# Order of the ScalarE work at the end of the first input-projection pass: weight rounding of units 6 to 8 against the q/k norm steps

A Trainium2 kernel in raw Bass, reviewed for correctness before it was run.

## The reference

~~~python
import math
import jax
import jax.numpy as jnp
from jax import lax
import numpy as np
D_MODEL = 1024
BATCH = 1
SEQ = 1024
DEPTH = 2
DEC_BATCH = 8
DEC_SEQ = 1
PAST_LEN = 1024
PAGE_SIZE = 128
HEAD_DIM = 64
N_HEADS_EVEN = D_MODEL // HEAD_DIM
HEADS_A = N_HEADS_EVEN // 2
HEADS_B = N_HEADS_EVEN - HEADS_A
D_A = HEADS_A * HEAD_DIM
D_B = HEADS_B * HEAD_DIM
D_MIX_EVEN = D_A + D_B
P_EVEN = 3 * D_A + HEADS_A + 3 * D_B
SCALE = HEAD_DIM ** -0.5
ROPE_DIM = HEAD_DIM // 4
ROPE_THETA = 500000.0
Q_BLOCK = 128
DILATIONS = (1, 4, 16)
DIL_BAND = 128
WIN_MAX = DIL_BAND * max(DILATIONS)
CHUNK = 128
D_C = D_MODEL
C_GROUPS = 8
C_GROUP_DIM = D_C // C_GROUPS
D_FF = -(-8 * D_MODEL // (3 * 256)) * 256
N_EVEN = (DEPTH + 1) // 2
N_ODD = DEPTH // 2
NORM_EPS = 1e-6
kernel_name = 'fox_dilated_gmlp_hybrid_step'
def rms_norm(x, g):
    xf = x.astype(jnp.float32)
    y = xf * lax.rsqrt(jnp.mean(xf * xf, axis=-1, keepdims=True) + NORM_EPS)
    return (y * g.astype(jnp.float32)).astype(x.dtype)
def layer_norm(x, g, b):
    xf = x.astype(jnp.float32)
    xc = xf - jnp.mean(xf, axis=-1, keepdims=True)
    y = xc * lax.rsqrt(jnp.mean(xc * xc, axis=-1, keepdims=True) + NORM_EPS)
    return (y * g.astype(jnp.float32) + b.astype(jnp.float32)).astype(x.dtype)
def partial_rope(x, pos):
    half = ROPE_DIM // 2
    inv_freq = ROPE_THETA ** (-jnp.arange(0, ROPE_DIM, 2, dtype=jnp.float32) / ROPE_DIM)
    ang = pos.astype(jnp.float32)[:, None] * inv_freq[None, :]
    cos = jnp.cos(ang)[:, None, :]
    sin = jnp.sin(ang)[:, None, :]
    xr = x[..., :ROPE_DIM].astype(jnp.float32)
    x1, x2 = xr[..., :half], xr[..., half:]
    rot = jnp.concatenate([x1 * cos - x2 * sin, x2 * cos + x1 * sin], axis=-1).astype(x.dtype)
    return jnp.concatenate([rot, x[..., ROPE_DIM:]], axis=-1)
def even_project(h, pos, w_in, b_f, g_qa, g_ka, g_qb, g_kb):
    n, t, _ = h.shape
    z = h @ w_in
    ob = 3 * D_A + HEADS_A
    heads = lambda u, nh: u.reshape(n, t, nh, HEAD_DIM)
    qa = rms_norm(heads(z[..., 0:D_A], HEADS_A), g_qa)
    ka = rms_norm(heads(z[..., D_A:2 * D_A], HEADS_A), g_ka)
    va = heads(z[..., 2 * D_A:3 * D_A], HEADS_A)
    logf = jax.nn.log_sigmoid(z[..., 3 * D_A:ob].astype(jnp.float32) + b_f.astype(jnp.float32))
    qb = partial_rope(rms_norm(heads(z[..., ob:ob + D_B], HEADS_B), g_qb), pos)
    kb = partial_rope(rms_norm(heads(z[..., ob + D_B:ob + 2 * D_B], HEADS_B), g_kb), pos)
    vb = heads(z[..., ob + 2 * D_B:ob + 3 * D_B], HEADS_B)
    return qa, ka, va, logf, qb, kb, vb
def fox_block(q, c_q, pos_q, k, v, c_k, pos_k):
    s = jnp.einsum('nqhe,nkhe->nhqk', q, k, preferred_element_type=jnp.float32) * SCALE
    s = s + (jnp.swapaxes(c_q, 1, 2)[..., :, None] - jnp.swapaxes(c_k, 1, 2)[..., None, :])
    s = jnp.where(pos_k[None, :] <= pos_q[:, None], s, -jnp.inf)
    p = jax.nn.softmax(s, axis=-1)
    return jnp.einsum('nhqk,nkhe->nqhe', p, v.astype(jnp.float32))
def fox_attention(q, k, v, c_q, c_k, pos_q, pos_k):
    n, t, h, e = q.shape
    if t <= Q_BLOCK or t % Q_BLOCK != 0:
        return fox_block(q, c_q, pos_q, k, v, c_k, pos_k)
    nb = t // Q_BLOCK
    qb = q.reshape(n, nb, Q_BLOCK, h, e).swapaxes(0, 1)
    cb = c_q.reshape(n, nb, Q_BLOCK, h).swapaxes(0, 1)
    pb = pos_q.reshape(nb, Q_BLOCK)
    out = lax.map(lambda blk: fox_block(blk[0], blk[1], blk[2], k, v, c_k, pos_k), (qb, cb, pb))
    return out.swapaxes(0, 1).reshape(n, t, h, e)
def dilated_band_prompt(q, k, v, dil):
    n, s_len, h, e = q.shape
    band = DIL_BAND
    L = s_len // dil
    nb = -(-L // band)
    Lp = nb * band
    def sub(t):
        t = t.reshape(n, L, dil, h, e).transpose(0, 2, 1, 3, 4)
        return jnp.pad(t, ((0, 0), (0, 0), (0, Lp - L), (0, 0), (0, 0)))
    def band_keys(t):
        tp = jnp.pad(t, ((0, 0), (0, 0), (band, 0), (0, 0), (0, 0)))
        prev = tp[:, :, :Lp].reshape(n, dil, nb, band, h, e)
        cur = t.reshape(n, dil, nb, band, h, e)
        return jnp.concatenate([prev, cur], axis=3)
    qs = sub(q).reshape(n, dil, nb, band, h, e)
    kb = band_keys(sub(k))
    vb = band_keys(sub(v))
    s = jnp.einsum('ngbqhe,ngbkhe->ngbhqk', qs, kb, preferred_element_type=jnp.float32) * SCALE
    qi = jnp.arange(band)[:, None]
    ki = jnp.arange(2 * band)[None, :]
    dist = qi + band - ki
    key_ok = (jnp.arange(nb)[:, None] * band - band + jnp.arange(2 * band)[None, :]) >= 0
    valid = ((dist >= 0) & (dist <= band))[None, :, :] & key_ok[:, None, :]
    s = jnp.where(valid[:, None, :, :], s, -jnp.inf)
    m = jnp.max(s, axis=-1, keepdims=True)
    ex = jnp.exp(s - m)
    l = jnp.sum(ex, axis=-1, keepdims=True)
    out = jnp.einsum('ngbhqk,ngbkhe->ngbqhe', ex / l, vb.astype(jnp.float32))
    lse = (m + jnp.log(l))[..., 0]
    out = out.reshape(n, dil, Lp, h, e)[:, :, :L].transpose(0, 2, 1, 3, 4).reshape(n, s_len, h, e)
    lse = lse.transpose(0, 1, 2, 4, 3).reshape(n, dil, Lp, h)[:, :, :L].transpose(0, 2, 1, 3).reshape(n, s_len, h)
    return out, lse
def dilated_mixture_prompt(q, k, v):
    outs, lses = [], []
    for dil in DILATIONS:
        o, l = dilated_band_prompt(q, k, v, dil)
        outs.append(o)
        lses.append(l)
    w = jax.nn.softmax(jnp.stack(lses, axis=0), axis=0)
    return jnp.sum(w[..., None] * jnp.stack(outs, axis=0), axis=0)
def dilated_mixture_decode(q, kc, vc, pos_q, first_pos):
    j = jnp.arange(DIL_BAND + 1, dtype=jnp.int32)
    dil = jnp.array(DILATIONS, dtype=jnp.int32)
    idx = (pos_q - first_pos)[:, None, None] - dil[None, :, None] * j[None, None, :]
    valid = idx >= 0
    idxc = jnp.maximum(idx, 0)
    kg = jnp.take(kc, idxc, axis=1)
    vg = jnp.take(vc, idxc, axis=1)
    s = jnp.einsum('nthe,ntpjhe->ntphj', q, kg, preferred_element_type=jnp.float32) * SCALE
    s = jnp.where(valid[None, :, :, None, :], s, -jnp.inf)
    m = jnp.max(s, axis=-1, keepdims=True)
    ex = jnp.exp(s - m)
    l = jnp.sum(ex, axis=-1, keepdims=True)
    o = jnp.einsum('ntphj,ntpjhe->ntphe', ex / l, vg.astype(jnp.float32))
    lse = (m + jnp.log(l))[..., 0]
    w = jax.nn.softmax(lse, axis=2)
    return jnp.sum(w[..., None] * o, axis=2)
def merge_heads(oa, ob, w_out, dtype):
    n, t = oa.shape[:2]
    o = jnp.concatenate([oa.reshape(n, t, D_A), ob.reshape(n, t, D_B)], axis=-1).astype(dtype)
    return o @ w_out
def even_prompt(h, pos, proj, w_out):
    qa, ka, va, logf, qb, kb, vb = even_project(h, pos, *proj)
    c = jnp.cumsum(logf, axis=1)
    oa = fox_attention(qa, ka, va, c, c, pos, pos)
    ob = dilated_mixture_prompt(qb, kb, vb)
    return merge_heads(oa, ob, w_out, h.dtype), ka, va, logf, kb, vb
def even_sample(h, pos, proj, w_out, cache_a_k, cache_a_v, cache_a_logf, state_b_k, state_b_v, page_table, li):
    n, t, _ = h.shape
    qa, ka, va, logf, qb, kb, vb = even_project(h, pos, *proj)
    ka_past = cache_a_k[li, page_table].reshape(n, PAST_LEN, HEADS_A, HEAD_DIM)
    va_past = cache_a_v[li, page_table].reshape(n, PAST_LEN, HEADS_A, HEAD_DIM)
    lf_past = cache_a_logf[li, page_table].reshape(n, PAST_LEN, HEADS_A)
    kc = jnp.concatenate([ka_past, ka], axis=1)
    vc = jnp.concatenate([va_past, va], axis=1)
    c = jnp.cumsum(jnp.concatenate([lf_past.astype(jnp.float32), logf], axis=1), axis=1)
    pos_k = jnp.arange(PAST_LEN + t, dtype=jnp.int32)
    oa = fox_attention(qa, kc, vc, c[:, PAST_LEN:], c, pos, pos_k)
    buf_len = state_b_k.shape[2]
    kbc = jnp.concatenate([state_b_k[li], kb], axis=1)
    vbc = jnp.concatenate([state_b_v[li], vb], axis=1)
    ob = dilated_mixture_decode(qb, kbc, vbc, pos, PAST_LEN - buf_len)
    return merge_heads(oa, ob, w_out, h.dtype), ka, va, logf, kb, vb
def chunk_mix(v, w_s, b_s):
    n, t, _ = v.shape
    tp = -(-t // CHUNK) * CHUNK
    vp = jnp.pad(v, ((0, 0), (0, tp - t), (0, 0))).reshape(n, tp // CHUNK, CHUNK, C_GROUPS, C_GROUP_DIM)
    mask = jnp.tril(jnp.ones((CHUNK, CHUNK), dtype=bool))
    w = jnp.where(mask[None], w_s, 0.0)
    o = jnp.einsum('gts,ncsgd->nctgd', w, vp) + jnp.swapaxes(b_s, 0, 1)[None, None, :, :, None]
    return o.reshape(n, tp, D_C)[:, :t]
def chunk_gmlp(h, w_in, g_v, b_v, w_s, b_s, w_out):
    z = jax.nn.gelu(h @ w_in, approximate=False)
    u, v = z[..., :D_C], z[..., D_C:]
    v = layer_norm(v, g_v, b_v)
    return (u * chunk_mix(v, w_s, b_s).astype(u.dtype)) @ w_out, v
def swiglu(h, w_gate_up, w_down):
    gu = h @ w_gate_up
    return (jax.nn.silu(gu[..., :D_FF]) * gu[..., D_FF:]) @ w_down
def setup_inputs(seed: int = 0) -> dict:
    key = jax.random.key(seed)
    ks = jax.random.split(key, 32)
    n_pages = PAST_LEN // PAGE_SIZE
    n_used = DEC_BATCH * n_pages
    n_phys = (5 * n_used + 3) // 4
    buf_len = min(WIN_MAX, PAST_LEN)
    nrm = lambda k, shape, scale: jax.random.normal(k, shape, jnp.float32) * scale
    gain = lambda k, shape: 1.0 + 0.02 * jax.random.normal(k, shape, jnp.float32)
    page_table = jax.random.permutation(ks[7], n_phys)[:n_used].reshape(DEC_BATCH, n_pages).astype(jnp.int32)
    return {
        'x_prompt': nrm(ks[0], (BATCH, SEQ, D_MODEL), 1.0),
        'x_sample': nrm(ks[1], (DEC_BATCH, DEC_SEQ, D_MODEL), 1.0),
        'cache_a_k': nrm(ks[2], (N_EVEN, n_phys, PAGE_SIZE, HEADS_A, HEAD_DIM), 1.0),
        'cache_a_v': nrm(ks[3], (N_EVEN, n_phys, PAGE_SIZE, HEADS_A, HEAD_DIM), 1.0),
        'cache_a_logf': jax.nn.log_sigmoid(nrm(ks[4], (N_EVEN, n_phys, PAGE_SIZE, HEADS_A), 1.0)),
        'state_b_k': nrm(ks[5], (N_EVEN, DEC_BATCH, buf_len, HEADS_B, HEAD_DIM), 1.0),
        'state_b_v': nrm(ks[6], (N_EVEN, DEC_BATCH, buf_len, HEADS_B, HEAD_DIM), 1.0),
        'page_table': page_table,
        'norm_mix': gain(ks[8], (DEPTH, D_MODEL)),
        'norm_ffn': gain(ks[9], (DEPTH, D_MODEL)),
        'w_in_even': nrm(ks[10], (N_EVEN, D_MODEL, P_EVEN), D_MODEL ** -0.5),
        'b_forget': nrm(ks[11], (N_EVEN, HEADS_A), 0.1),
        'g_q_a': gain(ks[12], (N_EVEN, HEAD_DIM)),
        'g_k_a': gain(ks[13], (N_EVEN, HEAD_DIM)),
        'g_q_b': gain(ks[14], (N_EVEN, HEAD_DIM)),
        'g_k_b': gain(ks[15], (N_EVEN, HEAD_DIM)),
        'w_out_even': nrm(ks[16], (N_EVEN, D_MIX_EVEN, D_MODEL), D_MIX_EVEN ** -0.5),
        'w_in_c': nrm(ks[17], (N_ODD, D_MODEL, 2 * D_C), D_MODEL ** -0.5),
        'g_v_c': gain(ks[18], (N_ODD, D_C)),
        'b_v_c': nrm(ks[19], (N_ODD, D_C), 0.02),
        'w_spatial': nrm(ks[20], (N_ODD, C_GROUPS, CHUNK, CHUNK), CHUNK ** -0.5),
        'b_spatial': nrm(ks[21], (N_ODD, C_GROUPS, CHUNK), 0.02),
        'w_out_c': nrm(ks[22], (N_ODD, D_C, D_MODEL), D_C ** -0.5),
        'w_gate_up': nrm(ks[23], (DEPTH, D_MODEL, 2 * D_FF), D_MODEL ** -0.5),
        'w_down': nrm(ks[24], (DEPTH, D_FF, D_MODEL), D_FF ** -0.5),
    }
def reference(x_prompt, x_sample, cache_a_k, cache_a_v, cache_a_logf, state_b_k, state_b_v, page_table,
              norm_mix, norm_ffn, w_in_even, b_forget, g_q_a, g_k_a, g_q_b, g_k_b, w_out_even,
              w_in_c, g_v_c, b_v_c, w_spatial, b_spatial, w_out_c, w_gate_up, w_down):
    pos_p = jnp.arange(SEQ, dtype=jnp.int32)
    pos_s = PAST_LEN + jnp.arange(DEC_SEQ, dtype=jnp.int32)
    keep = min(WIN_MAX, SEQ)
    ak_p, av_p, alf_p, bk_p, bv_p = [], [], [], [], []
    ak_s, av_s, alf_s, bk_s, bv_s = [], [], [], [], []
    cv_s = []
    xp, xs = x_prompt, x_sample
    for layer in range(DEPTH):
        hp = rms_norm(xp, norm_mix[layer])
        hs = rms_norm(xs, norm_mix[layer])
        li = layer // 2
        if layer % 2 == 0:
            proj = (w_in_even[li], b_forget[li], g_q_a[li], g_k_a[li], g_q_b[li], g_k_b[li])
            yp, ka, va, lf, kb, vb = even_prompt(hp, pos_p, proj, w_out_even[li])
            ak_p.append(ka)
            av_p.append(va)
            alf_p.append(lf)
            bk_p.append(kb[:, SEQ - keep:])
            bv_p.append(vb[:, SEQ - keep:])
            ys, ka, va, lf, kb, vb = even_sample(hs, pos_s, proj, w_out_even[li], cache_a_k, cache_a_v,
                                                 cache_a_logf, state_b_k, state_b_v, page_table, li)
            ak_s.append(ka)
            av_s.append(va)
            alf_s.append(lf)
            bk_s.append(kb)
            bv_s.append(vb)
        else:
            cpar = (w_in_c[li], g_v_c[li], b_v_c[li], w_spatial[li], b_spatial[li], w_out_c[li])
            yp, _ = chunk_gmlp(hp, *cpar)
            ys, v_rows = chunk_gmlp(hs, *cpar)
            cv_s.append(v_rows)
        xp = xp + yp
        xs = xs + ys
        xp = xp + swiglu(rms_norm(xp, norm_ffn[layer]), w_gate_up[layer], w_down[layer])
        xs = xs + swiglu(rms_norm(xs, norm_ffn[layer]), w_gate_up[layer], w_down[layer])
    return (xp, xs, jnp.stack(ak_p), jnp.stack(av_p), jnp.stack(alf_p), jnp.stack(bk_p), jnp.stack(bv_p),
            jnp.stack(ak_s), jnp.stack(av_s), jnp.stack(alf_s), jnp.stack(bk_s), jnp.stack(bv_s), jnp.stack(cv_s))
_drawn_inputs = setup_inputs
def setup_inputs(seed=0):
    import zlib
    import numpy as np
    out = dict(_drawn_inputs(seed))
    spreads = {}
    factors = {'norm_ffn': 2.827,
     'g_q_a': 8.0,
     'g_k_a': 2.805,
     'g_q_b': 8.0,
     'g_k_b': 2.977,
     'g_v_c': 8.677,
     'b_v_c': 8.387,
     'b_spatial': 19.863}
    for name, (base, spread) in spreads.items():
        noise = np.random.default_rng([zlib.crc32(name.encode()), seed]).standard_normal(out[name].shape)
        drawn = base * np.exp(spread * noise) if base else spread * noise
        out[name] = jnp.asarray(drawn.astype(out[name].dtype))
    for name, factor in factors.items():
        out[name] = (out[name] * factor).astype(out[name].dtype)
    return out
~~~

## The kernel before

This version passed the check below.

Parts that the change does not touch are left out, as marked.

~~~python
from contextlib import ExitStack
import concourse.bass as bass
from concourse import mybir
ALU = mybir.AluOpType
ACT = mybir.ActivationFunctionType
AX = mybir.AxisListType.X
F32 = mybir.dt.float32
F32R = mybir.dt.float32r
BF16 = mybir.dt.bfloat16
I32 = mybir.dt.int32
P = 128
D = 1024
KT = D // P
SEQ = 1024
NS = 8
T = NS + SEQ
TT = 1 + SEQ // P
HEADS = 8
HD = 64
DH = HEADS * HD
FF = 2816
FT = FF // P
GF = 2
STEPS = FT // GF
PAGES = 8
N_PHYS = 80
EPS = 1e-6
SCALE = HD ** -0.5
NEG = -1e30
BLOCKS = [(0, NS + 3 * P), (NS + 3 * P, 3 * P), (NS + 6 * P, 2 * P)]
NB = len(BLOCKS)
RAW = 2
SPL = 6
IN_UNITS = 4
SLOTS = PAGES + 3
LW = 32
LOG = SLOTS + 1
BASE_FG, BASE_OUT = 4, 25
BASE_F0 = BASE_OUT + 8
BASE_V = BASE_F0 + 6 * STEPS
BASE_U = BASE_V + 8
BASE_OC = BASE_U + 8
BASE_F1 = BASE_OC + 8
UNITS = BASE_F1 + 6 * STEPS
# ... lines 45 to 51 left out
class Counted:
    def __init__(self, sem, start):
        self.sem, self.start = sem, start
    def wait(self, eng, value):
        if not isinstance(value, int) or value > 0:
            eng.wait_ge(self.sem, value + self.start)
def is_first(i):
    return isinstance(i, int) and i == 0
def peeled_loop(eng, count, body):
# ... lines 61 to 63 left out
def build(nc, a):
    with ExitStack() as ctx:
        used = [nc.sbuf_base]
        ctx.enter_context(nc.sbuf_tensor("arena", [P, (nc.sbuf_usable_end - nc.sbuf_base) // 4 - 16], F32))
# ... lines 68 to 75 left out
        def sem(name):
            return ctx.enter_context(nc.semaphore(name))
# ... lines 78 to 100 left out
        BW = BLOCKS[0][1]
# ... lines 102 to 104 left out
        NH = 4
        hs = [place(f"hs{j}", [P, BW]) for j in range(NH)]
        norm_end = used[0]
        NX = 4
        xs_memory = used[0]
        xs = [place(f"xs{j}", [P, D]) for j in range(NX)]
        NZ = 3
# ... lines 112 to 137 left out
        VM_LATE = place("VM_LATE", [P, 2, D])
# ... lines 139 to 144 left out
        VM_EARLY = place("VM_EARLY", [P, 6, D])
# ... lines 146 to 152 left out
        RT = place("RT", [P, KT, P])
# ... lines 154 to 158 left out
        NY = 4
# ... lines 160 to 165 left out
        KR = 6
        assert LOG == 2 * KR
        NO = 4
# ... lines 169 to 172 left out
        QT = place("QT", [P, SEQ])
# ... lines 174 to 188 left out
        PT = [[place(f"PT{h}{j}", [P, 8 - j, P]) for j in range(2)] for h in range(2)]
        O = [place(f"O{j}", [P, P]) for j in range(NO)]
        MV = place("MV", [P, DH])
# ... lines 192 to 196 left out
        L = place("L", [P, LOG, HEADS])
# ... lines 198 to 217 left out
        ps = ctx.enter_context(nc.psum_tensor("ps", [P, 8, 512], F32))
        q_prompt = nc.dram_tensor("q_prompt", (2, SEQ, DH), F32).ap()
        q_sample = nc.dram_tensor("q_sample", (2, NS, DH), F32).ap()
        c_dram = nc.dram_tensor("c_dram", (HEADS, SEQ), F32).ap()
# ... lines 222 to 234 left out
        GU = 2 * NB * GF
        HB = NB * GF
        DN = NB * KT
        ffn_sem = {k: (sem(f"ffn_{k}"), n * STEPS) for k, n in (
            ("gu_ps", GU), ("silu", HB), ("hid", HB), ("high", HB), ("low", HB), ("dn_ps", DN), ("dn_add", DN))}
        FFN = [{k: Counted(x, n * j) for k, (x, n) in ffn_sem.items()} for j in range(2)]
# ... lines 241 to 286 left out
        def split_unit(pool, n, slot, released):
# ... lines 288 to 292 left out
            pool.tensor_tensor(l[:, :], r[:, :], h[:, :].bitcast(F32), ALU.subtract).then_inc(split_done, 1)
        def round_unit(act, n):
            wait_released(act, n - SPL)
            act.wait_ge(raw_in[n % RAW], raw_value(n, n))
# ... lines 297 to 310 left out
        NORMS = [None] + [{k: Counted(x, n * j) for k, (x, n) in norm_sem.items()} for j in range(3)]
# ... lines 312 to 359 left out
            norm_rstd(dve, s, b)
            for m in range(KT):
                if between:
                    between(m)
                norm_scale(dve, s, g, b, m)
                if m >= 2 and m % 2 == 0:
                    norm_low(dve, s, b, m - 2)
            norm_low(dve, s, b, KT - 2)
        def norm_apply_act(act, s, b, between=None):
            for m in range(KT):
                if between:
                    between(m)
                norm_high(act, s, b, m)
        def norm_apply_pool(pool, s, b):
            for m in range(1, KT, 2):
                norm_low(pool, s, b, m)
        def chain(out, pairs, last=None):
            for j, (w, x) in enumerate(pairs):
                ins = nc.tensor.matmul(out, w, x, start=(j == 0), stop=(j == len(pairs) - 1))
            return ins
        def split_products(w_high, w_low, x_high, x_low):
            return [(w_high, x_high), (w_high, x_low), (w_low, x_high)]
        def unit_products(n, c0, w):
            return [pr for k in range(KT)
                    for pr in split_products(Wh[n % SPL][:, k * P:(k + 1) * P], Wl[n % SPL][:, k * P:(k + 1) * P],
                                             Xh[:, k, c0:c0 + w], Xl[:, k, c0:c0 + w])]
        z_ps, z_free, z_squared, z_sum, z_root, z_rs, z_gain, z_rope1, z_done = (
            sem(n) for n in ("z_ps", "z_free", "z_squared", "z_sum", "z_root", "z_rs", "z_gain", "z_rope1", "z_done"))
        z_out = sems("z_out", NZ)
        bf_in, f_ps, f_out, ft_ps = sem("bf_in"), sem("f_ps"), sem("f_out"), sem("ft_ps")
        ZB = 3
        NZT = 3 * TT
        def wide_products(pe, n0, s0, tt, bank, first, final):
            t0, r = token_columns(tt), token_rows(tt)
            out = ps[0:r, bank, :]
            for k in range(KT):
                if first and k % 2 == 0:
                    pe.wait_ge(split_done, n0 + k // 2 + 1)
                h = Wh[(s0 + k // 2) % SPL][:, (k % 2) * DH:(k % 2 + 1) * DH]
                l = Wl[(s0 + k // 2) % SPL][:, (k % 2) * DH:(k % 2 + 1) * DH]
                xh, xl = Xh[:, k, t0:t0 + r], Xl[:, k, t0:t0 + r]
                nc.tensor.matmul(out, xh, h, start=(k == 0), stop=False)
                nc.tensor.matmul(out, xh, l, start=False, stop=False)
                last = nc.tensor.matmul(out, xl, h, start=False, stop=(k == KT - 1))
                if final and k % 2 == 1 and k < KT - 1:
                    last.then_inc(w_used, 1)
            return last
        def forget_products(pe, b):
            c0, w = BLOCKS[b]
            if b == 0:
                pe.wait_ge(split_done, BASE_FG + 1)
            positive_wait(pe, f_out, b)
            chain(ps[:, 7, 0:w], unit_products(BASE_FG, c0, w)).then_inc(f_ps, 1)
        def input_transpose(pe, tt):
            r = token_rows(tt)
            pe.wait_ge(x_in[tt % NX], 16 * (tt // NX + 1))
            positive_wait(pe, xt_act, tt - 1)
            for m in range(KT):
                last = nc.tensor.transpose(ps[:, 3 + 2 * (tt % 2) + m // 4, m % 4 * P:m % 4 * P + r],
                                           xs[tt % NX][0:r, m * P:(m + 1) * P], ident[0:r, 0:r])
            last.then_inc(xt_ps, 1)
        X_DVE = 2
        ACT_UNITS = (6, 7, 8)
        def input_low(eng, tt):
            r, t0 = token_rows(tt), token_columns(tt)
            eng.wait_ge(x_high, tt + 1)
            eng.tensor_tensor(Xl[:, :, t0:t0 + r], hx[tt % 2][:, :, 0:r], Xh[:, :, t0:t0 + r].bitcast(F32),
                              ALU.subtract).then_inc(x_low_dve if tt < X_DVE else x_low_pool, 1)
        def input_low_wait(eng, tt):
            if 0 <= tt < X_DVE:
                eng.wait_ge(x_low_dve, tt + 1)
            elif tt >= X_DVE:
                eng.wait_ge(x_low_pool, tt - X_DVE + 1)
        def input_square(act, tt):
            r = token_rows(tt)
            act.wait_ge(x_in[tt % NX], 16 * (tt // NX + 1))
            input_low_wait(act, tt - 2)
            act.activation(hx[tt % 2][0:r, :, :].rearrange("p m t -> p (m t)"), xs[tt % NX][0:r, :], ACT.Square,
                           accum_out=ssx[0:r, tt:tt + 1]).then_inc(x_squared, 1)
        def input_copy(act, tt):
            r, t0, bank = token_rows(tt), token_columns(tt), 3 + 2 * (tt % 2)
            act.wait_ge(xt_ps, tt + 1)
            act.activation(xT[:, :, t0:t0 + r], ps[:, bank:bank + 2, :].rearrange("p b (m t) -> p (b m) t", m=4)[:, :, 0:r],
                           ACT.Copy).then_inc(xt_act, 1)
        def input_high(act, tt):
            r, t0 = token_rows(tt), token_columns(tt)
            act.wait_ge(x_scaled, tt + 1)
            act.activation(Xh[:, :, t0:t0 + r], hx[tt % 2][:, :, 0:r], ACT.Copy).then_inc(x_high, 1)
        def input_act(act, tt):
            if tt < TT:
                input_square(act, tt)
                input_copy(act, tt)
                input_high(act, tt)
            if tt == TT - 1:
                act.activation(msx[:, :], ssx[:, :], ACT.Sqrt, bias=eps[:, 0:1], scale=1.0 / D).then_inc(x_std, 1)
        def input_scale(dve, tt):
            r, t0 = token_rows(tt), token_columns(tt)
            dve.wait_ge(x_squared, tt + 1)
            dve.tensor_scalar(eps_ms[0:r, tt:tt + 1], ssx[0:r, tt:tt + 1], EPS / D, EPS * EPS, ALU.mult, ALU.add)
            dve.wait_ge(xt_act, tt + 1)
            input_low_wait(dve, tt - 2)
            dve.tensor_tensor(hx[tt % 2][:, :, 0:r], xT[:, :, t0:t0 + r], gains[:, 0, :].unsqueeze(2).to_broadcast([P, KT, r]),
                              ALU.mult).then_inc(x_scaled, 1)
        def in_pe(pe):
            def step(i):
                for c in range(3):
                    start = is_first(i) and c == 0
                    base = 4 * c + (0 if start else 1)
                    for tt in range(TT):
                        q = c * TT + tt
                        if tt == 1 and not start:
                            pe.wait_ge(z_ps, i * NZT + c * TT)
                            pe.sem_inc(w_used, 1)
                        if start:
                            input_low_wait(pe, tt)
                        positive_wait(pe, z_free, i * NZT + q - ZB + 1)
                        last = wide_products(pe, i * 12 + base, base, tt, q % ZB, tt == 0, tt == TT - 1)
                        last.then_inc(z_ps, 1)
                        if start:
                            for t in ((2, 3) if tt == 0 else (tt + 3,) if tt + 3 < TT else ()):
                                input_transpose(pe, t)
                        if is_first(i) and c == 1 and tt < NB:
                            forget_products(pe, tt)
                        if is_first(i) and c == 1 and tt == NB + 1:
                            pe.wait_ge(f_ps, NB)
                            pe.sem_inc(w_used, 1)
                            forget_transpose(pe)
                    if is_first(i) and c == 1:
                        forget_sums(pe)
            pe.wait_ge(ident_in, 16)
            for tt in range(2):
                input_transpose(pe, tt)
            peeled_loop(pe, 2, step)
            pe.wait_ge(z_ps, 2 * NZT)
            pe.sem_inc(w_used, 1)
        def forget_transpose(pe):
            pe.wait_ge(f_out, NB)
            for tt in range(TT):
                t0 = token_columns(tt)
                last = nc.tensor.transpose(ps[:, 6, tt * HEADS:(tt + 1) * HEADS], fT[:, t0:t0 + P], ident[0:HEADS, 0:HEADS])
            last.then_inc(ft_ps, 1)
        def forget_sums(pe):
            pe.wait_ge(lg, 3)
            pe.wait_ge(zero_set, 2)
            pe.wait_ge(const_in, 16 * CONSTS)
            for u in range(SEQ // P):
                last = chain(ps[0:HEADS, 3 + u // 4, (u % 4) * P:(u % 4 + 1) * P],
                             [(lft[:, t + 1, :], tri[:, :] if t == u else ones[:, :]) for t in range(u + 1)])
            last.then_inc(c_ps, 1)
        def in_store(act, i, c, tt, q):
            r = token_rows(tt)
            dst = qkv_sample[c][i] if tt == 0 else qkv_prompt[c][i, (tt - 1) * P:tt * P, :]
            act.wait_ge(z_done, i * NZT + q + 1)
            act.dma_start(dst, zt[q % NZ][0:r, :]).then_inc(z_out[q % NZ], 16)
        def in_act(act):
            def step(i):
                for c in range(3):
                    for tt in range(TT):
                        if is_first(i) and c == 0 and tt > 0:
                            input_act(act, tt + 3)
                        if is_first(i) and c == 0 and tt == TT - 1:
                            for n in ACT_UNITS:
                                round_unit(act, n)
                        q, r = c * TT + tt, token_rows(tt)
                        if c < 2:
                            n = i * 2 * TT + q
                            act.wait_ge(z_ps, i * NZT + q + 1)
                            positive_wait(act, z_sum, n - 1)
                            act.activation(zsq[q % 2][0:r, :], ps[0:r, q % ZB, :], ACT.Square).then_inc(z_squared, 1)
                        if q > 0:
                            in_store(act, i, (q - 1) // TT, (q - 1) % TT, q - 1)
                        if c < 2:
                            act.wait_ge(z_sum, n + 1)
                            positive_wait(act, z_rs, n)
                            act.activation(zstd[0:r, :], ss[0:r, :], ACT.Sqrt, bias=eps_ms[0:r, tt:tt + 1],
                                           scale=1.0 / HD).then_inc(z_root, 1)
                        if is_first(i) and c == 1 and tt == 5:
                            forget_act(act)
                in_store(act, i, 2, TT - 1, NZT - 1)
            with nc.allow_non_contiguous_dma("512-byte and longer runs"):
                for n in range(4):
                    act.dma_start(raw_first[n][:, :].rearrange("p (a b) -> p a b", a=2),
                                  rows(a["w_in_even"], 2 * n, 2, 0, DH)).then_inc(raw_in[n] if n < RAW else raw_first_in[n - RAW], 16)
            def round_first(n):
                act.wait_ge(raw_in[n] if n < RAW else raw_first_in[n - RAW], 16)
                act.activation(Wh[n][:, :], raw_first[n][:, :], ACT.Copy).then_inc(split_high, 1)
            act.wait_ge(eps_set, 2)
            input_square(act, 0)
            round_first(0)
            input_copy(act, 0)
            input_high(act, 0)
            round_first(1)
            input_square(act, 1)
            input_copy(act, 1)
            round_first(2)
            input_high(act, 1)
            round_first(3)
            input_act(act, 2)
            input_act(act, 3)
            peeled_loop(act, 2, step)
        def in_dve(dve):
            def step(i):
                for c in range(3):
                    if is_first(i) and c == 2:
                        forget_sums_out(dve)
                    for tt in range(TT):
                        if is_first(i) and c == 0 and 0 < tt < TT - 3:
                            input_scale(dve, tt + 3)
                        if is_first(i) and c == 0 and tt == TT - 1:
                            dve.wait_ge(x_std, 1)
                            dve.reciprocal(rstd[:, :], msx[:, :]).then_inc(x_rstd, 1)
                        if is_first(i) and c == 1 and 0 < tt <= NB:
                            forget_copy(dve, tt - 1)
                        if is_first(i) and c == 1 and tt == 5:
                            forget_scores(dve)
                        if is_first(i) and c == 1 and tt == 7:
                            forget_logs(dve)
                        q, r = c * TT + tt, token_rows(tt)
                        z, n = zt[q % NZ], i * 2 * TT + q
                        z3 = z[0:r, :].rearrange("p (h e) -> p h e", h=HEADS)
                        p3 = ps[0:r, q % ZB, :].rearrange("p (h e) -> p h e", h=HEADS)
                        if c == 2:
                            positive_wait(dve, z_out[q % NZ], (i * (NZT // NZ) + q // NZ) * 16)
                            dve.wait_ge(z_ps, i * NZT + q + 1)
                            dve.tensor_scalar(z[0:r, :], ps[0:r, q % ZB, :], rstd[0:r, tt:tt + 1], None, ALU.mult).then_inc(z_free, 1)
                            dve.wait_ge(z_free, i * NZT + q + 1)
                            dve.tensor_scalar(ss[0:1, 0:1], z[0:1, 0:1], 1.0, None, ALU.mult).then_inc(z_done, 1)
                            continue
                        dve.wait_ge(z_squared, n + 1)
                        positive_wait(dve, z_root, n)
                        dve.tensor_reduce(ss[0:r, :], zsq[q % 2][0:r, :].rearrange("p (h e) -> p h e", h=HEADS), AX,
                                          ALU.add).then_inc(z_sum, 1)
                        dve.wait_ge(z_root, n + 1)
                        dve.reciprocal(zrs[0:r, :], zstd[0:r, :]).then_inc(z_rs, 1)
                        positive_wait(dve, z_out[q % NZ], (i * (NZT // NZ) + q // NZ) * 16)
                        dve.wait_ge(z_rs, n + 1)
                        dve.tensor_tensor(z3, p3, zrs[0:r, :].unsqueeze(2).to_broadcast([r, HEADS, HD]),
                                          ALU.mult).then_inc(z_free, 1)
                        dve.wait_ge(z_free, i * NZT + q + 1)
                        dve.tensor_tensor(z3, z3, gqk[0:r, bass.ds(2 * i + c, 1), :].to_broadcast([r, HEADS, HD]),
                                          ALU.mult).then_inc(z_gain, 1)
                        dve.wait_ge(z_gain, n + 1)
                        C = cs[0:r, bass.ds(i, 1), tt, 0:16].to_broadcast([r, HEADS, 16])
                        S1 = cs[0:r, bass.ds(i, 1), tt, 16:24].to_broadcast([r, HEADS, 8])
                        S2_ = cs[0:r, bass.ds(i, 1), tt, 24:32].to_broadcast([r, HEADS, 8])
                        dve.tensor_tensor(rope_u[0:r], z3[:, :, 0:16], C, ALU.mult)
                        dve.tensor_tensor(rope_w[0:r, :, 0:8], z3[:, :, 8:16], S1, ALU.mult)
                        dve.tensor_tensor(rope_w[0:r, :, 8:16], z3[:, :, 0:8], S2_, ALU.mult).then_inc(z_rope1, 1)
                        dve.wait_ge(z_rope1, n + 1)
                        dve.tensor_tensor(z3[:, :, 0:16], rope_u[0:r], rope_w[0:r], ALU.add).then_inc(z_done, 1)
            dve.wait_ge(gain_in, 16)
            input_scale(dve, 0)
            input_scale(dve, 1)
            input_low(dve, 0)
            input_low(dve, 1)
            input_scale(dve, 2)
            input_scale(dve, 3)
            dve.wait_ge(const_in, 16 * CONSTS)
            peeled_loop(dve, 2, step)
        lg, lg_a = sem("lg"), sem("lg_a")
        lf_out, c_ps, c_out = sem("lf_out"), sem("c_ps"), sem("c_out")
        att_const_in, page_in, lfp_in, db_ps = sem("att_const_in"), sem("page_in"), sem("lfp_in"), sem("db_ps")
        own_in, qrep_in = sem("own_in"), sems("qrep_in", 2)
        bias_in = sems("bias_in", 3)
        v_in = sems("v_in", 3)
        kring_in = sems("kring_in", KR)
        ring_in = sems("ring_in", 6)
        qk_in = sems("qk_in", 3)
        def forget_copy(dve, b):
            c0, w = BLOCKS[b]
            dve.wait_ge(f_ps, b + 1)
            dve.tensor_copy(fT[:, c0:c0 + w], ps[0:HEADS, 7, 0:w]).then_inc(f_out, 1)
        def forget_scores(dve):
            dve.wait_ge(bf_in, 16)
            dve.wait_ge(ft_ps, 1)
            dve.wait_ge(x_rstd, 1)
            z = ps[:, 6, 0:TT * HEADS].rearrange("p (t h) -> p t h", t=TT)
            dve.tensor_tensor(lf_t[2][:, :, :], z, rstd[:, :].unsqueeze(2).to_broadcast([P, TT, HEADS]), ALU.mult).then_inc(x_rstd, 1)
            dve.wait_ge(x_rstd, 2)
            dve.tensor_tensor(lf_t[0][:, :, :], lf_t[2][:, :, :], bf[:, :].unsqueeze(1).to_broadcast([P, TT, HEADS]), ALU.add).then_inc(lg, 1)
            dve.wait_ge(lg, 1)
            dve.scalar_tensor_tensor(lf_t[1][:, :, :], lf_t[0][:, :, :], -1.0, lf_t[0][:, :, :], ALU.mult, ALU.max).then_inc(lg, 1)
        def forget_logs(dve):
            dve.wait_ge(lg_a, 2)
            dve.scalar_tensor_tensor(lft[:, :, :], lf_t[0][:, :, :], 0.0, lf_t[3][:, :, :], ALU.min, ALU.subtract).then_inc(lg, 1)
        def forget_sums_out(dve):
            dve.wait_ge(c_ps, 1)
            dve.tensor_scalar(cneg[:, :], ps[0:HEADS, 3:5, :].rearrange("p a b -> p (a b)"), -1.0 / SCALE, None,
                              ALU.mult).then_inc(lg, 1)
        def forget_dve(dve):
            count = [4]
            def done(ins):
                count[0] += 1
                ins.then_inc(lg, 1)
                return count[0]
            dve.wait_ge(z_ps, 2 * NZT)
            dve.tensor_tensor(ustr[:, :], ones[:, :], tri[:, :], ALU.subtract)
            n = done(dve.tensor_tensor(lnd[:, :, :], lft[0:NS, 0, :].unsqueeze(1).to_broadcast([NS, NS, HEADS]),
                                       ident[0:NS, 0:NS].unsqueeze(2).to_broadcast([NS, NS, HEADS]), ALU.mult))
            dve.memset(L[:, :, :], 0.0)
            dve.wait_ge(db_ps, 1)
            dve.wait_ge(lf_out, 32)
            dve.memset(Lp[:, :, :], 0.0).then_inc(lp_zero, 1)
            dve.memset(Ls[:, :, :], 1.0)
            dve.tensor_copy(ident16[:, :], ident[:, :])
            dve.tensor_scalar(above16[:, :], tri[:, :], -1.0, -NEG, ALU.add, ALU.mult).then_inc(lp_zero, 1)
            inner = ps[:, 2, :].rearrange("p (s g h) -> p s g h", s=NS, g=PAGES)
            total = ps[:, 3, :].rearrange("p (s g h) -> p s g h", s=NS, g=PAGES)
            n = done(dve.tensor_scalar(acc[0][:, :, :], ps[:, 4, 0:NS * HEADS].rearrange("p (s h) -> p s h", s=NS),
                                       1.0, None, ALU.mult))
            for j, g in enumerate(reversed(range(PAGES))):
                dve.wait_ge(lg, n)
                dve.tensor_tensor(dbias[:, :, g, :], inner[:, :, g, :], acc[j % 2][:, :, :], ALU.add)
                n = done(dve.tensor_tensor(acc[(j + 1) % 2][:, :, :], total[:, :, g, :], acc[j % 2][:, :, :], ALU.add))
            dve.wait_ge(lg, n)
        def forget_act(act):
            act.wait_ge(lg, 2)
            act.activation(lf_t[2][:, :, :], lf_t[1][:, :, :], ACT.Exp, scale=-1.0).then_inc(lg_a, 1)
            act.wait_ge(lg_a, 1)
            act.activation(lf_t[3][:, :, :], lf_t[2][:, :, :], ACT.Ln, bias=1.0).then_inc(lg_a, 1)
        def forget_pe(pe):
            pe.wait_ge(lfp_in, 16 * NS * PAGES)
            pe.wait_ge(lg, 5)
            pe.wait_ge(z_free, 2 * NZT)
            flat = lfp[:, :, :].rearrange("p g h -> p (g h)")
            nc.tensor.matmul(ps[:, 2, :], ustr[:, :], flat, start=True, stop=True)
            nc.tensor.matmul(ps[:, 3, :], ones[:, :], flat, start=True, stop=True)
            nc.tensor.matmul(ps[:, 4, 0:NS * HEADS], ones[0:NS, :], lnd[:, :, :].rearrange("p s h -> p (s h)"),
                             start=True, stop=True).then_inc(db_ps, 1)
        def pages_sp(sp, part):
            if part == 0:
                sp.dma_start(pt[:, :], a["page_table"].rearrange("s g -> (s g)").rearrange("(o n) -> o n", o=1)).then_inc(page_in, 16)
# ... lines 692 to 731 left out
        PAIRS = 8
        NUNIT = 8 * PAIRS
        QK_AT = {0: 0, 2: 1, 4: 2, 5: 3}
        PARTS = [(512, 1024), (256, 512), (0, 256)]
        DCH = 10
        SAMPLE_FIRST, SAMPLE_EVERY = 3, 7
        TURN_AT, SPREAD_AT, SUM_AT, PAGES_AT, DILATED_AT = 6, 7, 8, 8, 9
        def unit(u):
            return u // 8, 7 - u % 8
        def chunks(u):
            n = P * (unit(u)[1] + 1)
            return [(512, n), (0, 512)] if n > 512 else [(0, n)]
        chunk_base, group_base = [0], [0]
        for u_ in range(NUNIT):
            chunk_base.append(chunk_base[-1] + len(chunks(u_)))
            group_base.append(group_base[-1] + 2 * (unit(u_)[1] // 4 + 1) + 1)
        def group(u, h, g):
            return group_base[u] + h * (unit(u)[1] // 4 + 1) + g
        def sample_at(u, at):
            it, k = divmod(u - SAMPLE_FIRST - at, SAMPLE_EVERY)
# ... lines 752 to 840 left out
        MROWS = (P, 3 * LW)
        VALUE_ORDER = [0, 1, 2, 3, 4, 5, 6, 7, 9, 10, 11]
        def att_pool(pool):
# ... lines 844 to 858 left out
            def split_out(u):
                it, qt = unit(u)
                cols = slice(NS + qt * P, NS + (qt + 1) * P)
                pool.wait_ge(o_out, u + 1)
# ... lines 863 to 876 left out
        def att_pe(pe):
# ... lines 878 to 886 left out
            def scores(u, c):
                it, qt = unit(u)
                if c >= len(chunks(u)):
                    return
# ... lines 891 to 906 left out
            def transpose_weights(u, h):
                if not 0 <= u < NUNIT:
                    return
                qt = unit(u)[1]
                pe.wait_ge(p_done, 2 * u + h + 1)
                for g in range(qt // 4 + 1):
# ... lines 913 to 929 left out
            def window(u):
                positive_wait(pe, o_out, u)
                if sample_at(u, DILATED_AT + 3) is not None:
                    pe.wait_ge(osamp, 2 * sample_at(u, DILATED_AT + 3) + 2)
                it, qt = unit(u)
                pe.wait_ge(pt_out, group_base[u + 1] - 1)
                for b in reversed(range(qt + 1)):
# ... lines 937 to 1009 left out
        def att_act(act):
            def numerators(u, h):
                if u >= NUNIT:
                    return
                n = P * (unit(u)[1] + 1)
                x = chunk_base[u + 1] - 1
                act.wait_ge(s_biased, 2 * x + h + 1)
# ... lines 1017 to 1019 left out
            def copy_weights(u, h):
                if not 0 <= u < NUNIT:
                    return
                qt = unit(u)[1]
                for g in range(qt // 4 + 1):
                    y = group(u, h, g)
# ... lines 1026 to 1068 left out
        def att_dve(dve):
            def step(ins):
                ins.then_inc(dch, 1)
            def biased(u, c):
                if u >= NUNIT or c >= len(chunks(u)):
                    return
                it, qt = unit(u)
                n = P * (qt + 1)
                c0, c1 = chunks(u)[c]
# ... lines 1078 to 1190 left out
        ATT_DONE = (osamp, 2 * NS + 2)
        HALF = KT // 2
        ORDER_NARROW = [(b, m) for m in range(HALF) for b in range(NB)] + [(b, m) for b in range(NB) for m in range(HALF, KT)]
# ... lines 1194 to 1278 left out
        GATES = [("gu", t, b, half) for t in range(GF) for b in range(NB) for half in range(2)]
        DOWNS = [[("dn", b, m, 0) for m in range(KT)] for b in range(NB)]
        BLOCK_GATES = [[("gu", t, b, half) for t in range(GF) for half in range(2)] for b in range(NB)]
        MIDDLE_STEP = GATES + DOWNS[0] + DOWNS[1] + DOWNS[2]
        FIRST_STEP = BLOCK_GATES[0] + BLOCK_GATES[1] + BLOCK_GATES[2] + DOWNS[0] + DOWNS[1] + DOWNS[2]
        LAST_STEP = BLOCK_GATES[0] + BLOCK_GATES[1] + DOWNS[0] + BLOCK_GATES[2] + DOWNS[1] + DOWNS[2]
        BY_T = [(t, b) for t in range(GF) for b in range(NB)]
        BY_BLOCK = [(t, b) for b in range(NB) for t in range(GF)]
        def ffn_pe(pe, f, base, norm, bank_free, after, between):
            def step(i, is_last):
                jobs = FIRST_STEP if is_first(i) else LAST_STEP if is_last else MIDDLE_STEP
                hidden = BY_BLOCK if by_block(i) else BY_T
                def consumed(p):
# ... lines 1292 to 1296 left out
                for p, (kind, x, y, half) in enumerate(jobs):
                    if p >= 6:
                        consumed(p - 6)
                    elif is_first(i):
                        bank_free(p)
                    else:
                        f["dn_add"].wait(pe, i * DN - 5 + p)
                    if kind == "gu":
                        t, b = x, y
                        c0, w = BLOCKS[b]
                        n = 2 * t + half
                        if is_first(i) and n == 0:
                            norm_ready(pe, norm, b)
                        if b == 0:
                            pe.wait_ge(split_done, base + i * 6 + n + 1)
                        chain(ps[:, p % 6, 0:w], unit_products(base + n, c0, w)).then_inc(f["gu_ps"].sem, 1)
                    else:
# ... lines 1314 to 1319 left out
                        chain(ps[:, p % 6, 0:w],
                              [pr for t in range(GF)
                               for pr in split_products(wh(base + 4 + t)[:, m * P:(m + 1) * P], wl(base + 4 + t)[:, m * P:(m + 1) * P],
                                                        Hh[:, t, c0:c0 + w], Hl[:, t, c0:c0 + w])]).then_inc(f["dn_ps"].sem, 1)
                    if is_first(i) and p == 0:
                        norm_total(pe, norm, NB - 1, NB * KT)
                    if after and is_last and p == len(BLOCK_GATES[0]) * 2 + KT:
# ... lines 1327 to 1329 left out
        def ffn_act(act, f, base, after, after_first):
            nxt = base + 6 * STEPS
            def step(i, is_last):
# ... lines 1333 to 1372 left out
                norm_root(act, after, 0)
                round_unit(act, nxt)
                def inner(m):
                    if m == 2:
                        high(4)
                        round_unit(act, nxt + 1)
                    if m == 4:
                        silu(5)
                        round_unit(act, nxt + 2)
                    if m == 6:
                        high(5)
                        round_unit(act, nxt + 3)
                    if m == 7:
                        square(1, 0)
# ... lines 1387 to 1397 left out
        def ffn_dve(dve, f, after, g, after_first, after_add):
            def step(i, is_last):
# ... lines 1400 to 1410 left out
                def add(b, m):
                    c0, w = BLOCKS[b]
                    q = b * KT + m
                    jobs = FIRST_STEP if is_first(i) else LAST_STEP if is_last else MIDDLE_STEP
                    f["dn_ps"].wait(dve, i * DN + q + 1)
                    x = xT[:, m, c0:c0 + w]
                    dve.tensor_tensor(x, ps[:, jobs.index(("dn", b, m, 0)) % 6, 0:w], x, ALU.add).then_inc(f["dn_add"].sem, 1)
                if not is_last:
                    for k in range(HB):
                        hide(k)
                    if is_first(i):
                        after_first()
                    for b in range(NB):
# ... lines 1424 to 1486 left out
        G = {n: sem(n) for n in names.split()}
        V_TILES = [1, 2, 3, 0, 4, 5, 6, 7, 8]
        V_BANKS = 6
# ... lines 1490 to 1497 left out
        def mixing_pe(i, is_last, p):
            pe = nc.tensor
            if is_first(i) and p == GU - 1:
                pe.wait_ge(G["g_in"], 16)
                NORMS[1]["root"].wait(pe, NB)
                for g in range(KT):
                    last = nc.tensor.transpose(ps[:, 6 + g // 4, (g % 4) * P:(g % 4 + 1) * P], wsp[:, g * P:(g + 1) * P], ident[:, :])
                    if g % 4 == 3:
                        last.then_inc(G["wt_ps"], 1)
            if is_first(i) and p == GU + KT - 1:
                pe.wait_ge(G["wt_done"], 2)
                pe.wait_ge(G["g_in2"], 32)
# ... lines 1510 to 1682 left out
        FIN = ((fin_lo, fin_act), (fin_hi, fin_dve))
# ... lines 1684 to 1716 left out
        FIN_AT = [(1, 1), (1, 3), (1, 5), (1, 7), (2, 3), (2, 5), (2, 7)]
        CONSTS = 11
        block = ctx.enter_context(nc.Block())
        @block.sync
        def _(sp):
# ... lines 1722 to 1751 left out
            def project(i):
                for c in range(3):
                    for j in range(IN_UNITS):
                        if is_first(i) and c == 0:
                            continue
                        n = 1 + 4 * c + j
                        src = a["w_in_even"][2 * j * P:(2 * j + 2) * P, bass.ds(i * (3 * DH + HEADS) + c * DH, DH)]
                        load_unit(sp, i * 12 + n, n, src.rearrange("(k p) n -> p k n", p=P), 2)
                        if is_first(i) and n in (10, 12):
                            pages_sp(sp, (n - 10) // 2)
                        if not is_first(i) and n in (4, 8):
                            pages_sp(sp, 1 + n // 4)
            project(0)
# ... lines 1765 to 1785 left out
        def _(pool):
# ... lines 1787 to 1792 left out
            for tt in range(X_DVE, TT):
                input_low(pool, tt)
                if tt in (4, 6):
                    split_ahead(pool, BASE_FG + (tt - 4) // 2)
            for n in ACT_UNITS:
                remainder_unit(pool, n)
            def project(i):
                for n in range(1, 13):
                    if not is_first(i) or n > ACT_UNITS[-1]:
                        split_unit(pool, i * 12 + n, n, lambda: positive_wait(pool, w_used, i * 12 + n - SPL + 1))
            peeled_loop(pool, 2, project)
# ... lines 1804 to 1881 left out
def kernel(**inputs):
# ... lines 1883 to 1892 left out
    a = {n: nc.dram_tensor(f"in_{n}", v.shape, mybir.dt.from_np(v.dtype), kind="ExternalInput").ap() for n, v in arrays.items()}
# ... lines 1894 to 1896 left out
    for n, shape in outs.items():
        a[n] = nc.dram_tensor(f"out_{n}", shape, F32, kind="ExternalOutput").ap()
# ... lines 1899 to 1908 left out
~~~

## The change

In the first projection pass, ScalarE rounds weight units 6, 7 and 8 so that GpSimd only has to form the remainders. The change issues these three roundings one token tile earlier, in tile 7, after that tile's square and the store of tile 6 and before its square root. The roundings then fill the time while VectorE reduces the squares. The weights for the second column group should be ready sooner for TensorE.

~~~diff
--- before.py
+++ after.py
@@ -516,19 +516,19 @@
                 for c in range(3):
                     for tt in range(TT):
                         if is_first(i) and c == 0 and tt > 0:
                             input_act(act, tt + 3)
-                        if is_first(i) and c == 0 and tt == TT - 1:
-                            for n in ACT_UNITS:
-                                round_unit(act, n)
                         q, r = c * TT + tt, token_rows(tt)
                         if c < 2:
                             n = i * 2 * TT + q
                             act.wait_ge(z_ps, i * NZT + q + 1)
                             positive_wait(act, z_sum, n - 1)
                             act.activation(zsq[q % 2][0:r, :], ps[0:r, q % ZB, :], ACT.Square).then_inc(z_squared, 1)
                         if q > 0:
                             in_store(act, i, (q - 1) // TT, (q - 1) % TT, q - 1)
+                        if is_first(i) and c == 0 and tt == TT - 2:
+                            for unit in ACT_UNITS:
+                                round_unit(act, unit)
                         if c < 2:
                             act.wait_ge(z_sum, n + 1)
                             positive_wait(act, z_rs, n)
                             act.activation(zstd[0:r, :], ss[0:r, :], ACT.Sqrt, bias=eps_ms[0:r, tt:tt + 1],
~~~

## The check

The check is the build for the chip, then a run in the instruction-level simulator with its race detector on. The run must end, and the outputs must be finite and agree with the reference within bounds. The ways it can end:

A. it passes
B. a data race: two accesses to the same memory (SBUF, PSUM or DRAM) that nothing orders, a PSUM bank conflict among them
C. a semaphore race: a wait that different increments can meet, or an increment or clear that is not ordered with a wait and can change what the wait sees
D. deadlock or hang: instructions wait on each other for ever, whether the build finds the cycle, the simulator stops, or the run times out
E. NaN or inf turns up in an output or on the way
F. wrong values: finite, but they differ from the reference by more than the check allows
G. a read of memory that was never written or still holds another tile's data, or an access out of bounds
H. the build refuses the kernel: no space, an operand or instruction that the hardware rules do not allow, or a check of the builder such as low-precision accumulation
I. the chip stops the program with an error

## The review, before the run

The change only reorders ScalarE's stream. The old order was Sqrt(7), round 6/7/8, Square(8). The new order is Square(7), store(6), round 6/7/8, Sqrt(7), Square(8). No increment or wait value changes, so the main risk is a circular wait.

**Least trusted place: the release waits inside `round_unit`, now ahead of Sqrt(7).**
- Units 6, 7 and 8 reuse the slots of units 0, 1 and 2. The matching pool code waits for `n - SPL + 1`, which gives `w_used` 1, 2 and 3.
- Those increments come from `wide_products` with `final` true, at k = 1, 3 and 5 of tile 8, c = 0.
- TensorE enters tile 8 after `positive_wait(pe, z_free, i * NZT + q - ZB + 1)`, which is 8 - 3 + 1 = 6. That is VectorE's normalisation of tile 5.
- ScalarE has already issued Sqrt(0) to Sqrt(6), so `z_free` can reach 7. Only the eighth increment needs the held Sqrt(7). The margin is one.
- Tile 8 also needs `x_low_pool` at 7. That follows `input_high(8)`, issued by `input_act(act, tt + 3)` at tile 5, and `input_scale(8)`, which VectorE issues at its tile 5. Both come earlier.
- The fourth `w_used` increment, at tile 1 of c = 1, needs unit 8 split. None of the three roundings should wait for it, and the same was true before the change.

**Raw buffers.**
- RAW = 2, so unit 8's load must follow unit 6's use of the same buffer.
- GpSimd reaches `remainder_unit` for 6 after `input_low(8)` and the split-ahead of units 4 and 5. None of these needs Sqrt(7).
- SP loads units 5 to 8 before any `pages_sp` call in `project(0)`. The bodies of `load_unit` and `wait_released` are not shown. What they can need was already available while ScalarE stood before Square(8), unless they depend on VectorE's tile 7.

**VectorE while ScalarE is held.** It reduces tile 7 because Square(7) has been issued, then waits for `z_root` at 8. `in_store` for tile 6 needs `z_done` 7, which follows Sqrt(6). Tile 7's wait on `z_out` needs the store of tile 4, already issued.

**Variables.** The loop variable is `unit`. Reusing `n` would have turned `act.wait_ge(z_sum, n + 1)` from 8 into 9, with no way to meet it. `unit` becomes local to `step`, which never calls the later function `unit(u)`. At c = 0, `n` is set before the roundings and keeps the value 7.

**PSUM.** Tile 7 is in bank 1 and tile 8 in bank 2. The next write to bank 1 is q = 10, after `z_free` 8. The write to bank 0 at q = 9 waits for 7, and bank 2 at q = 11 waits for 9. Delaying Sqrt(7) only holds TensorE back. `forget_products` uses bank 7, outside both the rotation and the transpose banks 3 to 6.

**SBUF.**
- `Wh[0..2]` is overwritten only after the matching `w_used`. `Wl` follows through `split_high` and GpSimd.
- `zsq[q % 2]`, `ss` and `zstd` keep their `z_sum`, `z_root` and `z_rs` waits.
- Work behind the roundings is no longer ordered after Sqrt(7). Its TensorE consumer at c = 1 has its own `z_free` waits.
- The page-table load follows later units. Input scratch is finished before Square(7), and the z scratch stays live through the whole phase, so aliasing with either is unlikely.

**Semaphore order.** GpSimd's split-ahead of 4 and 5 still precedes the roundings, through `input_low(8)`, TensorE tile 8 and `w_used`. The `split_high`, `split_done` and `raw_in` sequences therefore keep their order. The move runs only under `is_first(i)` and c = 0, once, as before.

**Numerics and build.** Operands, shapes and dtypes are the same, and nothing new is allocated.

Chances: A 90%, B 2%, C 2%, D 4%, E 0.3%, F 0.7%, G 0.4%, H 0.4%, I 0.2%.

Forecast: A

## The result

The version passed the check.

## An earlier try

An earlier version of this change failed with a semaphore race:

~~~text
SemaphoreRace: Activation (I-14419) increments semaphore 121:split_high from 7 to 8 and is not ordered after Pool (I-2849)'s wait for it >= 7, which can be met by Pool (I-2847) (incremented it to 7) and also by this update: on hardware the wait may pass after either.
~~~

From that version to this one:

~~~diff
--- before.py
+++ after.py
@@ -413,19 +413,19 @@
         def input_transpose(pe, tt):
             r = token_rows(tt)
             pe.wait_ge(x_in[tt % NX], 16 * (tt // NX + 1))
             positive_wait(pe, xt_act, tt - 1)
             for m in range(KT):
                 last = nc.tensor.transpose(ps[:, 3 + 2 * (tt % 2) + m // 4, m % 4 * P:m % 4 * P + r],
                                            xs[tt % NX][0:r, m * P:(m + 1) * P], ident[0:r, 0:r])
             last.then_inc(xt_ps, 1)
         X_DVE = 2
-        ACT_UNITS = (7, 8)
+        ACT_UNITS = (6, 7, 8)
         def input_low(eng, tt):
             r, t0 = token_rows(tt), token_columns(tt)
             eng.wait_ge(x_high, tt + 1)
             eng.tensor_tensor(Xl[:, :, t0:t0 + r], hx[tt % 2][:, :, 0:r], Xh[:, :, t0:t0 + r].bitcast(F32),
                               ALU.subtract).then_inc(x_low_dve if tt < X_DVE else x_low_pool, 1)
         def input_low_wait(eng, tt):
             if 0 <= tt < X_DVE:
                 eng.wait_ge(x_low_dve, tt + 1)
             elif tt >= X_DVE:
@@ -511,29 +511,29 @@
             dst = qkv_sample[c][i] if tt == 0 else qkv_prompt[c][i, (tt - 1) * P:tt * P, :]
             act.wait_ge(z_done, i * NZT + q + 1)
             act.dma_start(dst, zt[q % NZ][0:r, :]).then_inc(z_out[q % NZ], 16)
         def in_act(act):
             def step(i):
                 for c in range(3):
                     for tt in range(TT):
                         if is_first(i) and c == 0 and tt > 0:
                             input_act(act, tt + 3)
-                        if is_first(i) and c == 0 and tt == TT - 1:
-                            for n in ACT_UNITS:
-                                round_unit(act, n)
                         q, r = c * TT + tt, token_rows(tt)
                         if c < 2:
                             n = i * 2 * TT + q
                             act.wait_ge(z_ps, i * NZT + q + 1)
                             positive_wait(act, z_sum, n - 1)
                             act.activation(zsq[q % 2][0:r, :], ps[0:r, q % ZB, :], ACT.Square).then_inc(z_squared, 1)
                         if q > 0:
                             in_store(act, i, (q - 1) // TT, (q - 1) % TT, q - 1)
+                        if is_first(i) and c == 0 and tt == TT - 2:
+                            for unit in ACT_UNITS:
+                                round_unit(act, unit)
                         if c < 2:
                             act.wait_ge(z_sum, n + 1)
                             positive_wait(act, z_rs, n)
                             act.activation(zstd[0:r, :], ss[0:r, :], ACT.Sqrt, bias=eps_ms[0:r, tt:tt + 1],
                                            scale=1.0 / HD).then_inc(z_root, 1)
                         if is_first(i) and c == 1 and tt == 5:
                             forget_act(act)
                 in_store(act, i, 2, TT - 1, NZT - 1)
             with nc.allow_non_contiguous_dma("512-byte and longer runs"):
@@ -1788,19 +1788,18 @@
             pool.memset(ones[:, :], 1.0).then_inc(zero_set, 1)
             pool.wait_ge(zero_set, 2)
             for n in range(4):
                 pool.wait_ge(split_high, n + 1)
                 pool.tensor_tensor(Wl[n][:, :], raw_first[n][:, :], Wh[n][:, :].bitcast(F32), ALU.subtract).then_inc(split_done, 1)
             for tt in range(X_DVE, TT):
                 input_low(pool, tt)
                 if tt in (4, 6):
                     split_ahead(pool, BASE_FG + (tt - 4) // 2)
-            split_ahead(pool, SPL)
             for n in ACT_UNITS:
                 remainder_unit(pool, n)
             def project(i):
                 for n in range(1, 13):
                     if not is_first(i) or n > ACT_UNITS[-1]:
                         split_unit(pool, i * 12 + n, n, lambda: positive_wait(pool, w_used, i * 12 + n - SPL + 1))
             peeled_loop(pool, 2, project)
             att_pool(pool)
             pool.wait_ge(*ATT_DONE)
~~~

## Which parts matter

Each of these was run through the same check:

- the change without its part at lines 520 to 522 (from `if is_first(i) and c == 0 and tt == TT - 1:`) of the kernel before: failed with a data race ("RaceCondition: Single-core race (core 0) / WRITE(Wh0_65) without proper synchronization with prior op READ(Wh0_65) which is PE instruction #297, but this WRITE is only synchronized with PE instructions through #282. / Prior Instruction I-4458 :  PE Matmult out=[dt.float32@ps_set:[[4096, 8], [1, 512]]] in=[dt.float32r@Wh0_65_set:[[1024, 128], [1, 512]], dt.float32r@Xl_62_set+2064:[[8256, 128], [1, 8]]] start_tensor_calc=False stop_tensor_calc=False tile_size=(128, 32) tile_position=(0, 0) ")
- the change without its part at lines 531 to 531 (from `if c < 2:`) of the kernel before: deadlocked ("DeadlockException: Deadlock detected! / simulate(): machine quiescent with 43 timeline(s) still parked — deadlock: /   core 0 I-14423: parked on SemWait { wait: SyncWait { sync_type: semaphore, id: 141, ant_name: Some("z_ps"), wait_mode: sem_ge_imm, wait_value: Some(10), wait_reg: None }, receive_overhead_ns: 4 }")

## Why

The change moves three ScalarE roundings from the start of tile 8 to tile 7, between its Square and its Sqrt. Increments and wait values stay as they were. It holds because nothing the roundings wait for depends on the Sqrt they now precede.

**Release of the slots.** Units 6, 7 and 8 overwrite `Wh[0..2]`. `round_unit` begins with `wait_released(act, n - SPL)`, and the releases come from `last.then_inc(w_used, 1)` at k = 1, 3 and 5 of tile 8. TensorE enters tile 8 after `positive_wait(pe, z_free, i * NZT + q - ZB + 1)`, which is 8 - 3 + 1 = 6. In ScalarE's order Sqrt(0) to Sqrt(6) come before the roundings, so VectorE can bring `z_free` to 7.

The margin is one tile. Between Square(5) and Sqrt(5) the roundings would wait for tile 8. Tile 8 would wait for `z_free` 6, VectorE for `z_root` 6, and that Sqrt stands behind the roundings: a deadlock (not run).

**The old place had to go.** With the old block kept beside the new one, a second rounding wrote `Wh0`, and the detector reported a data race with PE instruction #297. The numbers can be counted. All 72 input transposes precede tile 8, and each tile has 24 matmuls.
- #282 is 72 + 8·24 + 18, the matmul at k = 5 of tile 8 that carries the third `w_used` increment.
- #297 is 72 + 9·24 + 9, the third product at k = 2 of the next column group's tile 0. The `Xl` offset 2064 = 2·1032 and the 8 columns agree. With base 5 that product reads unit 6 in slot 0.

The racing write is therefore the second rounding of unit 6. It had only the old releases to wait for, while unit 6 was already in use. The same text shows that the three roundings wait for no more than three `w_used` increments.

**The new place is needed.** Without the inserted block no one rounds units 6 to 8. The run deadlocked with a waiter on `z_ps` at 10. In the printed code that is ScalarE's `act.wait_ge(z_ps, i * NZT + q + 1)` at q = 9. TensorE is the holder: its tile q = 9 waits at k = 2 for `split_done` 7, which is unit 6. That GpSimd's `remainder_unit` waits there for the missing rounding is inferred, since its body is left out.

**Order on `split_high`.** The earlier try kept the old place but gave unit 6 to GpSimd and units 7 and 8 to ScalarE. GpSimd waited for `split_high` at 7, and ScalarE's step from 7 to 8 was not ordered after that wait.

Here the hand-over lies between units 5 and 6. GpSimd runs `split_ahead` for unit 5 at `tt in (4, 6)`, before `input_low` of tile 8. TensorE's tile 8 waits for that in `input_low_wait(pe, tt)`, and only then releases slot 0 to ScalarE. So ScalarE's increment for unit 6 follows GpSimd's last wait of the hand-over. The move keeps this order because it goes through `w_used`, not through Sqrt(7).

**The loop variable.** At the old place `n` was set again before use. At the new one `act.wait_ge(z_sum, n + 1)` follows. With `for n`, n would leave the loop as 8 and the wait would ask for 9. That needs Square(8), which is later in ScalarE's own order, so ScalarE would stop (not run). `unit` avoids it, and `step` never calls the function `unit(u)`.

**Not settled.** The load path for units 6 to 8 is partly left out; the pass shows only that it comes through. No run shows whether the new order is faster.

## On a chip

The pass does not show any time gained on a chip; nothing shown measures it. The release increment is attached to the matmul itself, and the Trainium skill's page on PSUM says that such an increment fires on completion and that matmuls complete in program order, so overwriting a slot after it rests on stated behaviour. No chip run is shown.

## The review in hindsight

The forecast was right. The deciding step was counting `z_free`: tile 8 needs 6, and 7 can be reached while Sqrt(7) is held. It also checked that `for n` would have turned the `z_sum` wait into 9, and traced the `split_high` hand-over through `input_low(8)`, TensorE tile 8 and `w_used`. That chain is what the earlier try lacked for its hand-over between units 6 and 7. The claim that none of the roundings waits for the fourth `w_used` is borne out by the race text, which stops at #282.

One sentence goes too far: "Input scratch is finished before Square(7)". Square(7) waits for `z_ps` 8, and tile 7 needs only `input_low(7)`, so GpSimd may still be reading `hx` for tile 8 then. It does no harm, because the first rounding waits for tile 8's release, which follows `input_low(8)`.

## What to carry to other kernels

When work moves earlier in an in-order engine's stream, follow each wait it contains back to its increments, and count whether any of them needs an instruction that now stands behind it. Remove the old copy with the move: a buffer rounded again after its release has been used up can race with the next reader, as a run here showed. Where two engines increment one semaphore in turn, name the chain that keeps the second engine's first increment from also meeting the first engine's last wait; the earlier try failed for want of one.
